# A change to a kernel

A Trainium2 kernel in raw Bass. Each change is traced through the code before it is run; then its result is given, and at the end why.

## The inputs

From the reference program:

~~~python
D_MODEL = 1024
BATCH = 1
SEQ = 256
DEPTH = 2
N_META = 16
N_A = DEPTH // 2
N_B = DEPTH - N_A
N_HEADS = 8
HEAD_DIM = D_MODEL // N_HEADS
D_FF = 2816
CONV_WIDTH = 3
BLOCK = 128
PAD = (-N_META) % BLOCK
LN_EPS = 1e-5
DEEPNORM_ALPHA = (2 * DEPTH) ** 0.25
DEEPNORM_BETA = (8 * DEPTH) ** -0.25
NEG_INF = -1e30
DEPTH_2 = 1
PAD_2 = BLOCK - N_META
EPS = 1e-6
NEG = -1e30
SSD_INNER = 2 * D_MODEL
SSD_HEADDIM = 64
SSD_HEADS = SSD_INNER // SSD_HEADDIM
SSD_GROUPS = 4
SSD_HPG = SSD_HEADS // SSD_GROUPS
SSD_STATE = 128
SSD_CONV = 4
SSD_XBC = SSD_INNER + 2 * SSD_GROUPS * SSD_STATE
ATT_HEADS = 16
ATT_KV_HEADS = 2
ATT_HEADDIM = 64
ATT_GQ = ATT_HEADS // ATT_KV_HEADS
WINDOW = 128
ATT_Q = ATT_HEADS * ATT_HEADDIM
ATT_KV = ATT_KV_HEADS * ATT_HEADDIM
REL_BUCKETS = 32
REL_MAX_DIST = 128
FFN_CONV = 3
N_BRANCH = 2
IN_WIDTHS = (SSD_INNER, SSD_XBC, SSD_HEADS, ATT_Q, ATT_KV, ATT_KV, D_MODEL, D_MODEL)
_drawn_inputs = setup_inputs
def setup_inputs(seed=0):
    out = dict(first_inputs(seed))
    for name, value in second_inputs(seed + 1).items():
        if name != "x":
            out[name + "_2"] = value
    return out
def setup_inputs(seed=0):
    import zlib
    import numpy as np
    out = dict(_drawn_inputs(seed))
    spreads = {}
    factors = {'ssd_conv_b_2': 7.92, 'attn_sinks_2': 8.0, 'gate_b_2': 2.719, 'ffn_conv_b_2': 8.0}
    for name, (base, spread) in spreads.items():
        noise = np.random.default_rng([zlib.crc32(name.encode()), seed]).standard_normal(out[name].shape)
        drawn = base * np.exp(spread * noise) if base else spread * noise
        out[name] = __import__('jax').numpy.asarray(drawn.astype(out[name].dtype))
    for name, factor in factors.items():
        out[name] = (out[name] * factor).astype(out[name].dtype)
    return out
~~~

## The kernel

This version passes the check below. Parts that the changes do not touch are left out, as marked.

~~~python
import math
from contextlib import ExitStack
import numpy as np
import concourse.bass as bass
from concourse import mybir
from concourse.alu_op_type import AluOpType as ALU
F32 = mybir.dt.float32
F32R = mybir.dt.float32r
ACT = mybir.ActivationFunctionType
AX = mybir.AxisListType
T = 272
NMETA = 16
D = 1024
KD = 8
FF = 2816
KF = 22
# ... lines 17 to 25 left out
def constants():
    ident = np.eye(128, dtype=np.float32)
# ... lines 28 to 38 left out
    both = np.concatenate([dm, db])
# ... lines 40 to 42 left out
    return {"c_ident": ident, "c_cm": cm, "c_tri": t432, "c_hot": hot,
            "c_smask": np.ascontiguousarray(smask)}
class Unit:
    def __init__(self, n, src, kg, g, ncol, first, last):
        self.n, self.src, self.kg, self.g, self.ncol = n, src, kg, g, ncol
        self.first, self.last = first, last
        self.step = -(-g // 4)
# ... lines 50 to 55 stand in the diff
        self.joint = joint
        self.after = 0
    def place(self, m):
        return (self.b0, 256 * m) if self.joint else (self.b0 + m, 0)
class Plan:
    def __init__(self):
        self.units, self.groups, self.at = [], {}, {}
        self.rate, self.credit, self.pending = 2, 0.0, 0
        self.ring, self.pair = (0, 2), 0
        self.pool = ()
        self.n_hi = self.n_lo = self.n_lop = self.n_acc = self.n_unit = 0
        self.bank = {}
    def queue(self, n):
# ... lines 69 to 73 left out
    def drain(self, name):
        self.at[name] = self.take(self.pending)
    def run(self, name, n):
        self.at[name] = self.take(n)
    def advance(self, share):
        if not self.pending:
            self.credit = 0.0
            return 0
        self.credit += self.rate * share / 24
        n = 0
        while self.credit >= 1:
# ... lines 85 to 90 stand in the diff
        b0 = self.ring[self.pair] if bank is None else bank
        own = []
# ... lines 93 to 108 stand in the diff
                    point += 2 - part
                    if point < 3 * g:
                        while point * 4 // (3 * g) > done:
                            done += 1
                            u.split_at[part * g + k + 1] = done
                        u.steps[part * g + k] = self.advance((2 - part) * 8 / g)
            self.units.append(u)
            own.append(u)
            if not u.last:
                self.n_unit += 1
            u.done = ("acc", self.n_acc + nch) if u.last else ("unit", self.n_unit)
        banks = [b0 + m for m in range(nch)] if bank is None else [bank]
        G = Group(name, own, nch, b0, self.n_acc, [self.bank.get(b) for b in banks], bank is not None)
        if own[-1].last:
            self.n_acc += nch
            for b, until in zip(banks, free if bank is None else free[1:]):
                self.bank[b] = until
        self.pending += queue
        G.after = self.advance(1)
        self.groups[name] = G
        return G
class Xs:
    def __init__(self, hi, lo, s_hi, s_lo, base, n0, n1, per=1):
        self.hi, self.lo, self.s_hi, self.s_lo, self.base = hi, lo, s_hi, s_lo, base
        self.n0, self.n1, self.per = n0, n1, per
class Side:
    def __init__(self, steps):
        self.steps = steps
    def run(self, n):
        for _ in range(n):
            next(self.steps)
# ... lines 140 to 143 left out
def idle(n):
    for _ in range(n):
        yield
# ... lines 147 to 150 left out
def build(nc, A, out, scratch, ctx):
    def sb(stack, name, shape, dt=F32):
        return stack.enter_context(nc.sbuf_tensor(name, shape, dt))
    def sem(name):
        return ctx.enter_context(nc.semaphore(name))
    NR, NH, LA = 6, 4, 3
    with ExitStack() as st:
        raw = [sb(st, f"raw{i}", [128, 2048]) for i in range(NR)]
    wl = [sb(ctx, f"wl{i}", [128, 2048], F32R) for i in range(NR)]
    wh = [sb(ctx, f"wh{i}", [128, 2048], F32R) for i in range(NH)]
    H = sb(ctx, "H", [128, KD, T])
    XHW, XLW = sb(ctx, "XH", [128, KD, T + 2], F32R), sb(ctx, "XL", [128, KD, T + 2], F32R)
    XH, XL = XHW[:, :, 0:T], XLW[:, :, 0:T]
    PB, GW = sb(ctx, "PB", [128, 8]), sb(ctx, "GW", [128, 16])
    PV = sb(ctx, "PV", [128, 4, 128])
    ident, identR = sb(ctx, "ident", [128, 128]), sb(ctx, "identR", [128, 128], F32R)
    mean1, mean5 = sb(ctx, "mean1", [128, 128]), sb(ctx, "mean5", [128, 128])
    cm, tri = sb(ctx, "cm", [128, T]), sb(ctx, "tri", [128, 432])
    RS, LNV, cc = sb(ctx, "RS", [128, T]), sb(ctx, "LNV", [128, T]), sb(ctx, "cc", [128, 4])
    PS = [ctx.enter_context(nc.psum_tensor(f"ps{i}", [128, 512], F32)) for i in range(8)]
    b1, cstk = ExitStack(), ExitStack()
    WF, FB, RB = sb(b1, "WF", [128, KD, 8]), sb(b1, "FB", [8, 1]), sb(b1, "RB", [32, 16])
# ... lines 173 to 206 left out
    XM, SMK = rf[0:16, 0:1024], rf[0:16, 1024:1024 + WS]
    HOT = SQ[0:32, :, :].rearrange("p a c -> p (a c)")[:, 0:WS]
    GC = CB[1][:, 256:256 + T]
    ffn_memory(2)
    class Softmax:
        def __init__(self, st, name):
            self.SS = [sb(st, f"{name}SS{i}", [128, 432]) for i in range(2)]
            self.P = [sb(st, f"{name}P{i}", [128, 432]) for i in range(3)]
            self.PT0, self.PT1, self.PT2 = (sb(st, f"{name}PT{i}", [128, n]) for i, n in enumerate((T, 256, 128)))
            self.MX, self.NM, self.SM, self.RC = ([sb(st, f"{name}{x}{i}", [128, 3]) for i in range(2)]
                                                  for x in ("MX", "NM", "SM", "RC"))
# ... lines 218 to 236 left out
    with ExitStack() as st:
        ZD, LD, BD = sb(st, "ZD", [32, T]), sb(st, "LD", [32, T]), sb(st, "BD", [32, 512])
        DTA = sb(st, "DTA", [128, 3, 128])
    CST, DCP = PS[6][:, 96:192], PS[6][:, 192:192 + T]
    with ExitStack() as st:
# ... lines 242 to 244 left out
        QR = [sb(st, f"QR{i}", [128, T]) for i in range(8)]
        KK = [sb(st, f"KK{g}", [128, T]) for g in range(2)]
        VV, VN = sb(st, "VV", [128, T]), sb(st, "VN", [128, 3, 128])
        SP = [sb(st, f"SP{i}", [128, 2, 432]) for i in range(2)]
        PT0, PT1, PT2 = (sb(st, f"swPT{i}", [128, 2, n]) for i, n in enumerate((T, 256, 128)))
        MX, NM, SM, RC, ES = (sb(st, f"sw{x}", [128, 2, 3]) for x in ("MX", "NM", "SM", "RC", "ES"))
# ... lines 251 to 264 left out
        SQ3 = SY
    ma.close()
    NO = T - NMETA
    with ExitStack() as st:
# ... lines 269 to 275 stand in the diff
    b2.close()
    s_raw = [sem(f"raw{i}") for i in range(NR)]
    s_x, s_c, s_p, s_f, s_b, s_d, s_out = (sem(f"dma_{n}") for n in ("x", "c", "p", "f", "b", "d", "out"))
    s_hi, s_lo, s_lop = sem("w_hi"), sem("w_lo"), sem("w_lop")
    s_acc, s_unit = sem("acc"), sem("unit")
    s_const, s_idr = sem("const"), sem("idr")
    s_xt, s_pt, s_par = sem("xt"), sem("pt"), sem("par")
    s_xh, s_xl = sem("xh"), sem("xl")
    s_hx, s_h, s_hm, s_h2 = sem("hx"), sem("h"), sem("hm"), sem("h2")
    s_sg, s_hp, s_hh, s_hl = sem("sg"), sem("hp"), sem("hh"), sem("hl")
    s_res, s_ls, s_mu = sem("res"), sem("ls"), sem("mu")
    s_cen, s_sq, s_var = sem("cen"), sem("sq"), sem("var")
    s_lnv, s_rs, s_scl = sem("lnv"), sem("rs"), sem("scl")
    s_fr = sem("fr")
    s_cr = sem("cr")
    s_qa = sem("qa")
    s_ct, s_cu, s_cy, s_cb, s_ch, s_cl = (sem(n) for n in ("ct", "cu", "cy", "cb", "ch", "cl"))
    s_cbz, s_lg, s_sp, s_cum = sem("cbz"), sem("lg"), sem("sp"), sem("cum")
    s_nc, s_nch, s_ncl, s_gt, s_ctt = (sem(n) for n in ("nc", "nch", "ncl", "gt", "ctt"))
    s_mt, s_st, s_smk = sem("mt"), sem("st"), sem("smk")
    s_kq, s_vmz, s_zr, s_vt, s_vm = sem("kq"), sem("vmz"), sem("zr"), sem("vt"), sem("vm")
    s_sc2, s_sc1, s_s2, s_s1 = (sem(n) for n in ("sc2", "sc1", "s2", "s1"))
    s_mx, s_nm, s_ex, s_es, s_sm, s_rc, s_pn = (sem(n) for n in ("mx", "nm", "ex", "es", "sm", "rc", "pn"))
    s_t6, s_p6, s_t7, s_p7, s_av = (sem(n) for n in ("t6", "p6", "t7", "p7", "av"))
    s_oh, s_ol, s_ah, s_al = sem("oh"), sem("ol"), sem("ah"), sem("al")
    s_sq2, s_sum, s_ut = sem("sq2"), sem("sum"), sem("ut")
    s_kz0, s_kz = sem("kz0"), sem("kz")
    s_z2, s_gk, s_gg, s_zs, s_ga = sem("z2"), sem("gk"), sem("gg"), sem("zs"), sem("ga")
    s_dc, s_sp2, s_dt, s_na, s_nega, s_cum2 = (sem(n) for n in ("dc", "sp2", "dt", "na", "nega", "cum2"))
    s_csh, s_csl, s_dT, s_dtt = sem("csh"), sem("csl"), sem("dT"), sem("dtt")
    s_cv, s_ctap, s_th, s_cz = sem("cv"), sem("ctap"), sem("th"), sem("cz")
    s_cb1, s_cbm, s_xt2, s_xd = sem("cb1"), sem("cbm"), sem("xt2"), sem("xd")
    s_eb, s_er, s_ee, s_em, s_y, s_yb, s_yz = (sem(n) for n in ("eb", "er", "ee", "em", "y", "yb", "yz"))
    s_bd, s_b2, s_d2, s_r2, s_x2, s_m2x = (sem(n) for n in ("bd", "b2", "d2", "r2", "x2", "m2x"))
    s_gsq, s_gadd, s_gsum, s_gn, s_yh, s_yl = (sem(n) for n in ("gsq", "gadd", "gsum", "gn", "yh", "yl"))
# ... lines 311 to 323 stand in the diff
    col, nrow, prows = {}, [0] * 4, []
    for t, parts in enumerate(rows):
        for name, how in parts:
            if how is None:
# ... lines 328 to 335 left out
    def pc(key, i):
        t, r0 = col[key]
        return PV[:, t, r0 + i:r0 + i + 1]
# ... lines 339 to 342 left out
    P = Plan()
    def two(s, base):
        return [(s, base + 1), (s, base + 2)]
    def plan_ffn(f, wg, wu, wd):
        P.ring = (0, 2, 4)
# ... lines 348 to 355 left out
        P.ring = (0, 2)
# ... lines 357 to 360 left out
        P.rate, P.credit = 4, 0.01
    def plan_root(i):
        assert P.pending in (10, 47, 19), P.pending
        P.run(("rs", i), 1)
        P.rate, P.credit = 3, 0.0
    P.credit = -6.0
# ... lines 367 to 369 left out
    P.ring = (0, 2, 4)
# ... lines 371 to 389 left out
    P.rate = 24
    plan_kv(0)
    P.drain("kv0")
    P.rate = 6
# ... lines 394 to 400 left out
    P.queue(sum(pipeline_steps(h, 8) for h in (8, 9, 10)))
    P.run("o", 2)
    P.rate, P.credit = 4.3, 0.0
# ... lines 404 to 406 left out
    P.rate, P.credit = 4, 0.0
# ... lines 408 to 410 left out
    P.bank[4], P.bank[5] = (s_s2, 8), (s_s1, 8)
# ... lines 412 to 414 left out
    P.ring = (0, 2, 4)
# ... lines 416 to 420 left out
    P.rate, P.credit = 4.2, 0.0
    for j in range(4):
        P.group(("q2", j), W_IN, KD, Q0 + 256 * j, 2, two(s_cr, 27 + 2 * j))
    P.ring = (0, 2)
    swa_free = P.bank[4], P.bank[5]
    P.queue(6 * 9 + 1)
    P.rate = 5.8
# ... lines 428 to 433 left out
    P.rate, P.pool = 6, (1, 3)
# ... lines 435 to 437 left out
    P.rate = 2
# ... lines 439 to 443 left out
    P.credit, P.rate, P.pool = -1.0, 8, (2,)
    for j in range(8):
        P.group(("xs", j), W_IN, KD, X_0 + 256 * j, 2, two(s_ctap, 6 * (4 + j) + 4))
        if j == 0:
            P.drain("cb")
# ... lines 449 to 453 left out
    P.rate, P.pool = 9, ()
# ... lines 455 to 460 left out
    P.drain("gn")
    P.rate, P.pool = 2, (2,)
    for j in range(4):
        P.group(("ys", j), A["w_ssd_branch_2"][0], 16, 256 * j, 2, two(s_m1, 2 * j))
    for j in range(4):
        P.group(("out2", j), A["w_out_2"][0], KD, 256 * j, 2, two(s_h2, 2 * j), queue=1)
    P.drain("out2")
    P.queue(1)
    P.rate, P.credit = 1.7, 0.0
    P.ring, P.pool = (0, 2, 4), ()
# ... lines 471 to 481 stand in the diff
    x_kv, x_f2 = Xs(KXH, KXL, s_xh, s_xl, 32, 0, T), Xs(XHW, XLW, s_xh, s_xl, 24, NMETA, T + 2)
    x_q, x_f3 = Xs(XH, XL, s_xh, s_xl, 40, NMETA, T), Xs(XHW, XLW, s_xh, s_xl, 48, NMETA, T + 2)
    x_mixu = Xs(UH, UL, s_xh, s_xl, 56, 0, T)
    x_mix, x_mixs = Xs(XH, XL, s_xh, s_xl, 64, 0, T), Xs(XH, XL, s_xh, s_xl, 64, TS, T)
    x_out, x_ff = Xs(XH, XL, s_xh, s_xl, 72, TS, T), Xs(XH, XL, s_xh, s_xl, 88, TS, T)
    x_ffu = Xs(XFH, XFL, s_xh, s_xl, 80, 0, NV)
    var_done = (1, 2, 3, 4, 5, 13)
# ... lines 489 to 495 stand in the diff
        for _ in range(n):
            e.matmul(PS[bank][:, 0:256], x[:, 0:128], x[:, 0:256], start=True, stop=True)
    def pe_mean(e, i, n0):
        mean = PS[7][:, n0:T]
# ... lines 500 to 502 left out
        e.matmul(mean, mean1[:], LNV[:, n0:T], start=True, stop=False)
# ... lines 504 to 506 left out
        e.matmul(mean, mean1[:], R[:, 7, n0:T], start=False, stop=True).then_inc(s_mu, 1)
    def pe_norm(e, i, n0, more=0):
# ... lines 509 to 518 left out
        e.matmul(PS[6][:, n0:T], mean1[:], R[:, 0, n0:T], start=True, stop=True).then_inc(s_var, 1)
# ... lines 520 to 547 left out
    def pe_fa(e, h):
        if h < 8:
# ... lines 550 to 574 left out
            for t, (k0, k1) in enumerate(QT):
                tr = e.transpose(PS[6][0:k1 - k0, 128 * t:128 * t + 128], v[:, k0:k1], ident[:])
# ... lines 577 to 656 left out
        for c0, q0, q1, k1 in ((0, 144, 272, T), (272, 16, 144, 144), (416, 0, 16, 16)):
# ... lines 658 to 684 left out
    def pe_steps(e):
# ... lines 686 to 733 left out
        for t, (k0, k1) in enumerate(QT):
            tr = e.transpose(PS[6][0:k1 - k0, 128 * t:128 * t + 128], VV[:, k0:k1], ident[:])
# ... lines 736 to 740 left out
        for i, (t0, t1) in enumerate(ST):
            tr = e.transpose(PS[6][0:t1 - t0, 32 * i:32 * i + 32], ZD[:, t0:t1], ident[0:32, 0:32])
# ... lines 743 to 776 left out
        for c in range(16):
# ... lines 778 to 787 left out
            for i, (t0, t1) in enumerate(ST):
                tr = e.transpose(PS[6][0:t1 - t0, 128 * i:128 * i + 128], x[:, t0:t1], ident[:])
# ... lines 790 to 820 left out
        for k in range(4):
            if k == 0:
                e.wait_ge(s_qa, 26)
            if k == 2:
                e.wait_ge(s_sq2, 8)
# ... lines 826 to 840 stand in the diff
        for u in G.units:
            h, size = u.n % NH, u.g * u.ncol
            hi = wh[h][:, 0:size].rearrange("p (k c) -> p k c", k=u.g)
            lo = wl[u.n % NR][:, 0:size].rearrange("p (k c) -> p k c", k=u.g)
# ... lines 845 to 852 left out
            for part in range(2):
                for k in range(u.g):
                    kk = u.kg + k
                    if part == 0 and k % u.step == 0:
                        where, count = u.lo[k // u.step]
                        e.wait_ge(s_lop if where == "pool" else s_lo, count)
                    if fresh and part == 0:
                        e.wait_ge(x.s_hi, x.base + x.per * (kk + 1))
                    if fresh and part == 1:
                        e.wait_ge(x.s_lo, x.base + x.per * (kk + 1))
                    xk = (x.lo if part else x.hi)[:, kk, x.n0:x.n1]
                    for m in range(G.nch):
                        b, c0 = G.place(m)
# ... lines 866 to 869 left out
                        mm = e.matmul(o, hi[:, k, c], xk, start=begin, stop=stop)
# ... lines 871 to 877 left out
    def tensor(e):
        side = Side(pe_steps(e))
        def gemms(names, x, fresh=True):
            for i, name in enumerate(names):
                gemm(e, side, name, x, fresh and i == 0)
                side.run(groups[name].after)
# ... lines 884 to 936 left out
        gemms([("bc", j) for j in range(4)], x_mix, False)
        gemms([("xs", 0)], x_mix, False)
        side.run(at["cb"])
        gemms([("xs", j) for j in range(1, 8)], x_mix, False)
        gemms([("gs", j) for j in range(4)] + [("ga", j) for j in (2, 3)], x_mixs, False)
        side.run(at["gn"])
        gemms([("ys", j) for j in range(4)], x_y)
        gemms([("out2", j) for j in range(4)], x_out)
# ... lines 945 to 961 stand in the diff
        t, r0 = col["ln_bias"]
        e.wait_ge(s_ls, 5 * i + 1)
        e.activation(XHW[:, :, T:T + 2], PV[:, t, r0 + 8 * i:r0 + 8 * i + 8].unsqueeze(2).to_broadcast([128, KD, 2]), ACT.Copy)
        for k in range(KD):
            e.wait_ge(s_cen, 5 * i + (1, 2, 3, 3, 4, 4, 5, 5)[k])
            e.activation(XH[:, k, n0:T], XC[:, k, n0:T], ACT.Copy, scale=pc("ln_gain", 8 * i + k)).then_inc(s_xh, 1)
        yield
        for j in range(4):
            w = 1 if j == 0 else 2
            for k in range(2 * j, 2 * j + 2, w):
                e.activation(R[:, k:k + w, n0:T], XC[:, k:k + w, n0:T], ACT.Square).then_inc(s_sq, 1)
# ... lines 973 to 979 left out
        for k in range(KD):
            e.wait_ge(s_scl, 8 * i + k + 1)
            e.activation(H[:, k, n0:T], XC[:, k, n0:T], ACT.Identity, scale=pc("ln_gain", 8 * i + k),
                         bias=pc("ln_bias", 8 * i + k)).then_inc(s_h, 1)
            yield
        if hi is not None:
            for k in range(KD):
                e.activation(hi[:, k, n0:T], XC[:, k, n0:T], ACT.Identity, scale=pc("ln_gain", 8 * i + k),
                             bias=pc("ln_bias", 8 * i + k)).then_inc(s_xh, 1)
                yield
            yield
    def act_norm5(e):
        n0 = NMETA
# ... lines 993 to 1000 left out
        for k in range(KD):
            e.wait_ge(s_scl, 40 + k + 1)
            e.activation(UH[:, k, n0:T], XC[:, k, n0:T], ACT.Identity, scale=GW[:, k:k + 1],
                         bias=GW[:, 8 + k:9 + k]).then_inc(s_xh, 1)
# ... lines 1005 to 1018 left out
    def act_ln(e, i, hi, n0):
# ... lines 1020 to 1034 left out
        if hi is not None:
            for k in range(KD):
                e.wait_ge(s_scl, 8 * i + k + 1)
                e.activation(hi[:, k, n0:T], XC[:, k, n0:T], ACT.Identity, scale=pc("ln_gain", 8 * i + k),
                             bias=pc("ln_bias", 8 * i + k)).then_inc(s_xh, 1)
                yield
        for k in range(KD):
            e.wait_ge(s_scl, 8 * i + k + 1)
            e.activation(H[:, k, n0:T], XC[:, k, n0:T], ACT.Identity, scale=pc("ln_gain", 8 * i + k),
                         bias=pc("ln_bias", 8 * i + k)).then_inc(s_h, 1)
# ... lines 1045 to 1054 left out
        e.activation(tmp, tmp, ACT.Exp, scale=-1.0).then_inc(s, 1)
        yield
        e.wait_ge(s, 3)
        e.activation(tmp, tmp, ACT.Ln, bias=cc[0:n, 2:3]).then_inc(s, 1)
        yield
    COLS = ((416, 432), (272, 416), (0, 272))
# ... lines 1061 to 1241 left out
    def act_heads(e):
# ... lines 1243 to 1288 left out
        for j in range(4):
            e.wait_ge(s_h2, 2 * j + 2)
            if j > 1:
                e.wait_ge(s_qa, 24 + j - 1)
            q = slice(2 * min(j, 1), 2 * min(j, 1) + 2)
# ... lines 1294 to 1312 stand in the diff
                which, count = units[u.n - NH].done
                e.wait_ge(s_acc if which == "acc" else s_unit, count)
        e.activation(wh[u.n % NH][:, c], raw[u.n % NR][:, c], ACT.Copy).then_inc(s_hi, 1)
    def splits(e, side, G, piece, upto=4):
        for u in G.units:
            ahead = units[u.n + LA] if u.n + LA < len(units) else None
            for point in range(2 * u.g):
                if point in u.split_at and ahead and u.split_at[point] < min(upto, ahead.npiece):
# ... lines 1321 to 1323 left out
    def scalar(e):
        side = Side(act_steps(e))
        def group(name):
            splits(e, side, groups[name], high)
            return PS[groups[name].b0], groups[name]
        def take(name, dst, s, m, scale=1.0):
            G = groups[name]
            e.wait_ge(s_acc, G.acc + m + 1)
            e.activation(dst, PS[G.b0 + m][:, 0:dst.shape[-1]], ACT.Copy, scale=scale).then_inc(s, 1)
        def ffn(f, n0):
            def gate(j):
                sg, G = SG[f][j % 2], groups["gate", f, j]
                if f == 0 and j > 1:
                    e.wait_ge(s_hl, 2 * (j - 2) + 2)
                for m in range(2):
                    if f:
                        e.wait_ge(s_fr, 44 * (f - 1) + 4 * j + m + 1)
                        e.activation(sg[:, m, n0:T], sg[:, m, n0:T], ACT.Silu,
                                     bias=PB[:, 4 * (j % 2) + m:4 * (j % 2) + m + 1]).then_inc(s_sg, 1)
# ... lines 1343 to 1365 left out
        def conv4(name, q, dst, free):
# ... lines 1367 to 1370 left out
            for m in range(2):
                e.wait_ge(s_acc, G.acc + m + 1)
                e.activation(dst[m], PS[G.b0 + m][:, 0:T], ACT.Identity, scale=pc("ssd_conv_w_2", 72 + c + m),
                             bias=pc("ssd_conv_b_2", c + m)).then_inc(s_cv, 1)
            side.run(G.after)
        def conv3(name, dst, c, free):
# ... lines 1377 to 1379 left out
            for m in range(2):
# ... lines 1381 to 1383 left out
                e.activation(dst[:, m, :], PS[G.b0 + m][:, 2:2 + NO], ACT.Identity, scale=fw(2, c + m),
                             bias=pc("ffn_conv_b_2", c + m)).then_inc(s_f0, 1)
# ... lines 1386 to 1399 left out
        for j in range(4):
# ... lines 1401 to 1406 left out
            for m in range(2):
                e.wait_ge(s_cr, 6 * j + m + 1)
                e.activation(CT[j % 2][:, m, :], CT[j % 2][:, m, :], ACT.Identity,
                             bias=PB[:, 4 * (j % 2) + m:4 * (j % 2) + m + 1]).then_inc(s_ct, 1)
# ... lines 1411 to 1462 left out
        for j in range(4):
# ... lines 1464 to 1469 left out
            if j == 1:
                for a in range(2):
                    pp = slice(64 * a, 64 * a + 64)
                    e.activation(DC[pp, :], DC2[pp, :].rearrange("p (c a) -> p c a", a=2)[:, :, a], ACT.Copy,
                                 scale=0.5).then_inc(s_dc, 1)
# ... lines 1475 to 1528 left out
        for j in range(4):
            group(("out2", j))
            for m in range(2):
                e.wait_ge(s_h2, 2 * j + m + 1)
                e.activation(XFH[:, 2 * j + m, :], H[:, 2 * j + m, TS:T], ACT.Copy,
                             scale=pc("norm_ffn_w_2", 2 * j + m)).then_inc(s_xh, 1)
            side.run(groups["out2", j].after)
        side.run(at["out2"])
        for j in range(11):
# ... lines 1538 to 1545 left out
            if j == 0:
                for k in range(KD):
                    e.wait_ge(s_ut, 8 + k + 1)
                    e.activation(XH[:, k, TS:T], UT2[:, k, 0:NV], ACT.Copy,
                                 scale=pc("norm_ffn_w_2", k)).then_inc(s_xh, 1)
            side.run(groups["fg", j].after)
            group(("fu", j))
            conv3(("fu", j), UP[j % 2], 2 * j, 88 + 2 * (j - 2) + 2)
            for m in range(2):
                e.wait_ge(s_fm, 2 * j + m + 1)
# ... lines 1556 to 1575 stand in the diff
        for j in range(4):
            w = 1 if j == 0 else 2
            for k in range(2 * j, 2 * j + 2, w):
                e.tensor_tensor(XC[:, k:k + w, n0:T], R[:, k:k + w, n0:T],
                                PS[7][:, n0:T].unsqueeze(1).to_broadcast([128, w, T - n0]),
# ... lines 1581 to 1593 left out
        e.wait_ge(s_rs, i + 1)
        for k in range(KD):
            e.tensor_tensor(XC[:, k, n0:T], XC[:, k, n0:T], RS[:, 0:T - n0], ALU.mult).then_inc(s_scl, 1)
# ... lines 1597 to 1614 left out
        n0, w = NMETA, col["norm_mix_w_2"][1]
# ... lines 1616 to 1856 left out
    def dve_heads(e):
# ... lines 1858 to 1926 left out
        yield
        for j in (1, 2):
            e.wait_ge(s_sq2, 4 + j + 1)
            if j == 2:
# ... lines 1931 to 1937 stand in the diff
            e.wait_ge(s_th, 2 * q + m + 1)
            e.scalar_tensor_tensor(out=dst[m], in0=TH[q % 2][:, m, :], scalar=1.0, in1=dst[m], op0=ALU.add,
                                   op1=ALU.mult).then_inc(s_cz, 1)
    def dve_gn_add(e, g):
        e.wait_ge(s_gsq, g + 1)
        e.tensor_tensor(SY[:, 0:2, :], SY[:, 0:2, :], SY[:, 2:4, :], ALU.add).then_inc(s_gadd, 1)
        e.wait_ge(s_gadd, 2 * g + 1)
        e.tensor_tensor(SY[:, 0, :], SY[:, 0, :], SY[:, 1, :], ALU.add).then_inc(s_gadd, 1)
# ... lines 1946 to 1950 left out
    def dve_gn_low(e, g):
        for k in range(4 * g, 4 * g + 4):
            e.wait_ge(s_yh, k + 1)
            e.scalar_tensor_tensor(out=YL[:, k, :], in0=YB[:, k, :], scalar=pc("ssd_norm_w_2", k),
                                   in1=YH[:, k, :].bitcast(F32), op0=ALU.mult, op1=ALU.subtract).then_inc(s_yl, 1)
    def dve_ssd_y(e, c):
        e.wait_ge(s_y, 2 * c + 2)
        if c == 0:
            e.wait_ge(s_dc, 2)
        e.scalar_tensor_tensor(out=YB[:, c, :], in0=CY[(c // 2) % 4][:, c % 2, TS:T], scalar=DC[:, c:c + 1],
                               in1=PS[7][:, TS:T], op0=ALU.mult, op1=ALU.add).then_inc(s_yb, 1)
# ... lines 1962 to 1968 stand in the diff
    def vector(e):
        side = Side(dve_steps(e))
        def group(name, upto=4):
            splits(e, side, groups[name], low, upto)
            return groups[name]
        def rooted(dst, G, m, p, s):
            n = dst.shape[-1]
            e.tensor_copy(PB[:, p:p + 1], PS[G.b0 + m][:, n:n + 1])
            e.tensor_tensor(dst, PS[G.b0 + m][:, 0:n], RS[:, 0:n], ALU.mult).then_inc(s, 1)
        def ffn(f, n0, h_done):
            def gate(j):
                sg, G = SG[f][j % 2], groups["gate", f, j]
                for m in range(2):
                    e.wait_ge(s_acc, G.acc + m + 1)
                    rooted(sg[:, m, n0:T], G, m, 4 * (j % 2) + m, s_fr)
            for j in range(11):
# ... lines 1985 to 1990 left out
                if late:
                    side.run(G.after)
                    side.run(at["rs", (0, 1, 2, 4)[f]])
                    e.wait_ge(s_rs, (0, 1, 2, 4)[f] + 1)
# ... lines 1995 to 2016 left out
        def residual(names, i, n0, h_done):
            for j, name in enumerate(names):
                G = group(name, (4, 4, 2, 0)[j] if i == 4 else 4)
                for m in range(2):
# ... lines 2021 to 2025 left out
                    b, c0 = G.place(m)
# ... lines 2027 to 2248 left out
        def add_h(G, j, n0):
            for m in range(2):
                k = 2 * j + m
                e.wait_ge(s_acc, G.acc + m + 1)
                e.tensor_tensor(H[:, k, n0:T], H[:, k, n0:T], PS[G.b0 + m][:, 0:T - n0], ALU.add).then_inc(s_h2, 1)
            side.run(G.after)
# ... lines 2255 to 2261 left out
        for j in range(11):
            s = j % 2
            side.run(conv3(("fg", j), 2 * j, GT[s], 22 + 2 * j).after)
            if j == 0:
                for k in range(KD):
                    e.tensor_tensor(UT2[:, k, 0:NV], H[:, k, TS:T], RS[:, 0:NV], ALU.mult).then_inc(s_ut, 1)
# ... lines 2268 to 2274 left out
            for m in range(2):
                k = 2 * j + m
                e.wait_ge(s_hh, 88 + k + 1)
                e.tensor_tensor(FL[:, k, :], UP[s][:, m, :], FH[:, k, :].bitcast(F32), ALU.subtract).then_inc(s_hl, 1)
# ... lines 2279 to 2293 stand in the diff
            e.wait_ge(s_xl, c + 1)
            e.tensor_tensor(H[:, c, :], XH[:, c, :].bitcast(F32), XL[:, c, :].bitcast(F32), ALU.add).then_inc(s_hx, 1)
            yield
        yield from idle(19 + 19 + 28)
# ... lines 2298 to 2309 left out
        for r in range(9):
            yield from idle(3)
            if r < 8:
                P2 = SP[r % 2]
                e.wait_ge(s_rc, 8 + r + 1)
                for q in (2, 1, 0):
                    (c0, c1), n = COLS[q], 16 if q == 0 else 128
                    e.tensor_tensor(P2[0:n, :, c0:c1], P2[0:n, :, c0:c1],
                                    RC[0:n, :, q:q + 1].to_broadcast([n, 2, c1 - c0]), ALU.mult).then_inc(s_pn, 1)
# ... lines 2319 to 2338 left out
            yield from idle((c % 2 == 0 and c < 14) + (c > 6) + (c > 13))
        pool_ssd_y(e, 14)
        yield
        yield
# ... lines 2343 to 2357 stand in the diff
        for q in (2, 1):
            c0, c1 = COLS[q]
            e.tensor_scalar(Pt[:, c0:c1], Pt[:, c0:c1], sm.RC[i][:, q:q + 1], None, ALU.mult).then_inc(s_pn, 1)
    def pool_ssd_y(e, c):
        e.wait_ge(s_yb, c + 1)
        if c == 0:
            e.wait_ge(s_zs, 16)
        e.tensor_tensor(YB[:, c, :], YB[:, c, :], ZS[:, c, :], ALU.mult).then_inc(s_yz, 1)
# ... lines 2366 to 2372 stand in the diff
    def pool(e):
        side = Side(pool_steps(e))
        def group(name):
            splits(e, side, groups[name], low_pool)
            side.run(groups[name].after)
# ... lines 2378 to 2471 left out
        for n in ("ys", "out2"):
            for j in range(4):
                group((n, j))
        side.run(at["out2"])
# ... lines 2476 to 2484 stand in the diff
        e.dma_start(ident[:], A["c_ident"]).then_inc(s_x, 16)
        e.dma_start(X0[:], A["meta"]).then_inc(s_x, 16)
        for u in units:
            if u.n >= NR:
                which, count = units[u.n - NR].done
# ... lines 2490 to 2499 stand in the diff
    block.gpsimd(pool)
    block.scalar(scalar)
    block.vector(vector)
    block.tensor(tensor)
# ... lines 2504 to 2510 left out
    A = {n[3:]: nc.dram_tensor(n, a.shape, mybir.dt.from_np(a.dtype), kind="ExternalInput").ap()
         for n, a in arrays.items()}
# ... lines 2513 to 2517 left out
~~~

## The check

Each version is built for the chip and then run in the instruction-level simulator with its race detector on. The run must end, and the outputs must be finite and agree with the reference within bounds. A version can fail by a data race, a semaphore race, a deadlock, NaN or inf, wrong values, a read of memory that it has not written, or a refusal by the build. The simulator fills memory that was never written with NaN and refuses most reads of bytes that still belong to an earlier tile. The race detector takes semaphore waits and drains, with what follows from them, as order. Queue order serves between TensorE's matmuls and transposes, except in the row-tile case below; on another engine it does not order a compute instruction's write after an earlier compute instruction's read, whatever the distance. It also counts as data races, when nothing orders them, two engines on one PSUM bank and 32-partition quadrant, reads included; two matmuls from different row tiles of one tiling mode into one bank and quadrant; and two Pool instructions in which different Q7 cores both read or both write the same 16 partitions, the cores being counted from each operand's start partition. A wait on an engine's compute instruction covers its earlier compute instructions. Most reads of SBUF or PSUM bytes last written under another tensor's name are refused, padding included.

## Change 1, to the kernel above

~~~diff
--- before.py
+++ after.py
@@ -50,6 +50,13 @@
         self.npiece = -(-g // self.step)
         self.hi, self.lo, self.pool = [], [], ()
         self.steps, self.split_at = [0] * (2 * g), {0: 0}
+        self.cut = [slice(q * self.step * ncol, min(g, (q + 1) * self.step) * ncol) for q in range(self.npiece)]
+class Rows(Unit):
+    def __init__(self, n, src, kg, ncol, last):
+        super().__init__(n, src, kg, 2, ncol, kg == 0, last)
+        self.npiece = 4
+        self.split_at = {q: q for q in range(4)}
+        self.cut = [slice(k * ncol + c, k * ncol + c + ncol // 2) for c in (0, ncol // 2) for k in range(2)]
 class Group:
     def __init__(self, name, units, nch, b0, acc, free, joint):
         self.name, self.units, self.nch, self.b0, self.acc, self.free = name, units, nch, b0, acc, free
@@ -85,6 +92,24 @@
             self.credit -= 1
             n += self.take(1)
         return n
+    def pieces(self, u):
+        u.pool = self.pool
+        for q in range(u.npiece):
+            self.n_hi += 1
+            u.hi.append(self.n_hi)
+            if q in self.pool:
+                self.n_lop += 1
+                u.lo.append(("pool", self.n_lop))
+            else:
+                self.n_lo += 1
+                u.lo.append(("dve", self.n_lo))
+    def rows(self, name, src, kg, nk):
+        u = Rows(len(self.units), src[kg * 128:(kg + 2) * 128, :], kg, src.shape[1], kg + 2 == nk)
+        self.pieces(u)
+        self.n_unit += 1
+        u.done = ("unit", self.n_unit)
+        self.units.append(u)
+        self.groups[name] = Group(name, [u], 0, 6, self.n_acc, [], False)
     def group(self, name, src, nk, c0, nch, free, parts=None, queue=0, bank=None):
         if bank is None:
             self.pair = (self.pair + 1) % len(self.ring)
@@ -93,16 +118,7 @@
         for kg, g in parts or [(kg, min(8, nk - kg)) for kg in range(0, nk, 8)]:
             u = Unit(len(self.units), src[kg * 128:(kg + g) * 128, c0:c0 + 128 * nch], kg, g, 128 * nch,
                      kg == 0, kg + g == nk)
-            u.pool = self.pool
-            for q in range(u.npiece):
-                self.n_hi += 1
-                u.hi.append(self.n_hi)
-                if q in self.pool:
-                    self.n_lop += 1
-                    u.lo.append(("pool", self.n_lop))
-                else:
-                    self.n_lo += 1
-                    u.lo.append(("dve", self.n_lo))
+            self.pieces(u)
             point = done = 0
             for part in range(2):
                 for k in range(g):
@@ -269,7 +285,8 @@
         UT2 = sb(st, "UT2", [128, KD, T])
         FH, FL = sb(st, "FH", [128, KF, NO], F32R), sb(st, "FL", [128, KF, NO], F32R)
         with ExitStack() as st2:
-            OT, FN, SQF = sb(st2, "OT", [128, 2, D]), sb(st2, "FN", [128, 4, NO]), sb(st2, "SQF", [128, 3, NO])
+            OT, WB, SQJ, FS = (sb(st2, n, w) for n, w in (("OT", [128, 2, D]), ("WB", [128, D]), ("SQJ", [128, 512]),
+                                                         ("FS", [128, 8])))
         XFH, XFL = sb(st, "XFH", [128, KD, NV], F32R), sb(st, "XFL", [128, KD, NV], F32R)
         UP = [sb(st, f"UP{i}", [128, 2, NO]) for i in range(2)]
         GT = [sb(st, f"GT{i}", [128, 2, NO]) for i in range(2)]
@@ -311,13 +328,15 @@
     s_vs, s_gl, s_gr = sem("vs"), sem("gl"), sem("gr")
     s_gs2, s_gsg, s_m1, s_m2 = sem("gs2"), sem("gsg"), sem("m1"), sem("m2")
     s_f0, s_ft, s_fs, s_fm = sem("f0"), sem("ft"), sem("fs"), sem("fm")
-    s_lsq, s_lacc, s_fn, s_lt, s_ms, s_oa, s_od = (sem(n) for n in ("lsq", "lacc", "fn", "lt", "ms", "oa", "od"))
+    s_wb = sem("dma_wb")
+    s_fsq, s_fse, s_wm = sem("fsq"), sem("fse"), sem("wm")
+    s_oa, s_od = sem("oa"), sem("od")
     rows = [
         [("ln_gain", "l a (c p) -> (l a c) p"), ("ln_bias", "l a (c p) -> (l a c) p"),
          ("conv_w", "l k (c p) -> (l k c) p"), ("norm_mix_w_2", "l (c p) -> (l c) p")],
         [("ssd_conv_w_2", "l k (c p) -> (l k c) p"), ("ssd_conv_b_2", "l (c p) -> (l c) p"),
          ("norm_ffn_w_2", "l (c p) -> (l c) p")],
-        [("ffn_conv_w_2", None), ("norm_final_w_2", "(c p) -> c p"),
+        [("ffn_conv_w_2", None),
          ("ssd_norm_w_2", "l (c p) -> (l c) p"), ("gate_b_2", "l a (c p) -> (l a c) p")],
         [("ffn_conv_w_2", None), ("ffn_conv_b_2", "l (c p) -> (l c) p")],
     ]
@@ -471,11 +490,12 @@
     for j in range(11):
         P.group(("fg", j), A["w_ffn_in_2"][0], KD, FF + 256 * j, 2, two(s_ft, 8 * j + 2))
         P.group(("fu", j), A["w_ffn_in_2"][0], KD, 256 * j, 2, two(s_ft, 8 * j + 6))
-    P.ring, P.rate = (0, 2), 8
-    for j in range(4):
-        G = P.group(("fd", j), A["w_ffn_out_2"][0], KF, 256 * j, 2, two(s_h2, 8 + 2 * j), queue=4)
-    P.drain("last")
-    stat_bank, stat_free = 2 - G.b0, P.bank[2 - G.b0]
+    assert not P.pending
+    fd_pair = P.ring[(P.pair + 1) % 3]
+    fd_bank, fd_free = (6, 7, fd_pair, fd_pair + 1), (P.bank[fd_pair], P.bank[fd_pair + 1])
+    for j in range(KF // 2):
+        P.rows(("fd", j), A["w_ffn_out_2"][0], 2 * j, KF)
+    fd_acc = P.n_acc
     units, groups, at = P.units, P.groups, P.at
     x_0 = Xs(XH, XL, s_xh, s_xl, 0, 0, T)
     x_conv, x_f1 = Xs(XHW, XLW, s_xh, s_xl, 8, 0, T + 2), Xs(XHW, XLW, s_xh, s_xl, 16, 0, T + 2)
@@ -489,7 +509,6 @@
     x_hid = [Xs(HH[f], HL[f], s_hh, s_hl, 22 * f, n0, T) for f, n0 in enumerate((0, 0, NMETA, NMETA))]
     x_ch, x_o = Xs(CH, CL, s_ch, s_cl, 0, 0, T), Xs(OH, OL, s_oh, s_ol, 0, NMETA, T)
     x_a, x_y = Xs(AH, AL, s_ah, s_al, 0, 0, NV), Xs(YH, YL, s_yh, s_yl, 0, 0, NV)
-    x_fd = Xs(FH, FL, s_hh, s_hl, 88, 0, NO)
     def src3(ps, n, sl=None):
         return ps.rearrange("p (a c) -> p a c", a=n)
     def pe_warm(e, n, x, bank):
@@ -826,15 +845,38 @@
             mm = e.matmul(PS[6][:, 0:NV], mean1[:], SQ3[:, k, :], start=k == 0, stop=k == 3)
         mm.then_inc(s_sum, 1)
         yield
-        for k in range(KD):
-            yield
-            b, i = 4 + k // 2, k % 4
-            e.wait_ge(s_fn, k + 1)
+    def pe_last(e):
+        e.wait_ge(s_rs, 8)
+        e.wait_ge(s_yb, 16)
+        e.wait_ge(s_h2, 8)
+        for t in range(2):
+            for half in range(2):
+                if t:
+                    e.wait_ge(*fd_free[half])
+                for k in range(4):
+                    n0 = NMETA + 128 * t
+                    e.matmul(PS[fd_bank[2 * t + half]][:, 128 * k:128 * k + 128], H[:, 4 * half + k, n0:n0 + 128],
+                             ident[:], is_transpose=True, start=k == 0, stop=False)
+        for j in range(KF // 2):
+            u = groups["fd", j].units[0]
+            hi, lo = wh[u.n % NH], wl[u.n % NR]
             for t in range(2):
-                c0 = 256 * t + 128 * (k % 2)
-                tr = e.transpose(PS[b][:, c0:c0 + 128], FN[:, i, 128 * t:128 * t + 128], ident[:])
-            tr.then_inc(s_lt, 1)
-            yield
+                for half in range(2):
+                    o = PS[fd_bank[2 * t + half]][:]
+                    for k in range(2):
+                        kk, q = u.kg + k, 2 * half + k
+                        if t == 0:
+                            e.wait_ge(s_lo, u.lo[q][1])
+                        if t == 0 and half == 0:
+                            e.wait_ge(s_hl, 88 + kk + 1)
+                        xh, xl = (x[:, kk, 128 * t:128 * t + 128] for x in (FH, FL))
+                        e.matmul(o, xh, hi[:, u.cut[q]], start=False, stop=False)
+                        e.matmul(o, xh, lo[:, u.cut[q]], start=False, stop=False)
+                        mm = e.matmul(o, xl, hi[:, u.cut[q]], start=False, stop=u.last and k == 1)
+                    if u.last:
+                        mm.then_inc(s_acc, 1)
+            if not u.last:
+                mm.then_inc(s_unit, 1)
     def gemm(e, side, name, x, fresh=False):
         G = groups[name]
         N = x.n1 - x.n0
@@ -945,17 +987,7 @@
         side.run(at["out2"])
         for j in range(11):
             gemms([("fg", j), ("fu", j)], x_ff if j > 1 else x_ffu, j in (0, 2))
-        gemms([("fd", j) for j in range(4)], x_fd)
-        side.run(at["last"])
-        e.wait_ge(*stat_free)
-        for t in range(2):
-            q, o = slice(128 * t, 128 * t + 128), PS[stat_bank][:, t:t + 1]
-            e.wait_ge(s_lacc, 5)
-            e.matmul(o, SQF[:, 0, q], mean1[:, 0:1], start=True, stop=False)
-            e.wait_ge(s_lsq, 8)
-            e.matmul(o, SQF[:, 1, q], mean1[:, 0:1], start=False, stop=False)
-            mm = e.matmul(o, SQF[:, 2, q], mean1[:, 0:1], start=False, stop=True)
-        mm.then_inc(s_ms, 1)
+        pe_last(e)
     def act(e, o, i, f, **kw):
         return e.activation(o, i, f, **kw)
     def act_norm(e, i, n0, hi=None):
@@ -1294,19 +1326,8 @@
             e.activation(SQ3[:, q, :], H[:, 2 * j:2 * j + 2, TS:T], ACT.Square).then_inc(s_sq2, 1)
             yield
         yield
-        for k in range(KD):
-            i = 1 + k % 2 if k else 0
-            e.wait_ge(s_h2, 8 + k + 1)
-            if k > 2:
-                e.wait_ge(s_lacc, k - 2)
-            e.activation(SQF[:, i, :], H[:, k, NMETA:T], ACT.Square).then_inc(s_lsq, 1)
-            yield
-            if k > 3:
-                e.wait_ge(s_lt, k - 3)
-            e.activation(FN[:, k % 4, :], H[:, k, NMETA:T], ACT.Copy, scale=pc("norm_final_w_2", k)).then_inc(s_fn, 1)
-            yield
     def high(e, u, q):
-        c = slice(q * u.step * u.ncol, min(u.g, (q + 1) * u.step) * u.ncol)
+        c = u.cut[q]
         if q == 0:
             e.wait_ge(s_raw[u.n % NR], 16 * (u.n // NR + 1))
             if u.n >= NH:
@@ -1556,20 +1577,26 @@
                 e.activation(FH[:, 2 * j + m, :], UP[j % 2][:, m, :], ACT.Copy).then_inc(s_hh, 1)
             side.run(groups["fu", j].after)
         e.preload_act_table_set("natural_log_exp_and_others")
-        for j in range(4):
+        for j in range(KF // 2):
             group(("fd", j))
-            side.run(groups["fd", j].after)
-        side.run(at["last"])
-        e.wait_ge(s_ms, 1)
-        e.activation(LNV[:, 0:2], PS[stat_bank][:, 0:2], ACT.Ln, bias=cc[:, 1:2]).then_inc(s_lnv, 1)
-        e.wait_ge(s_lnv, 9)
-        e.activation(RS[:, 0:2], LNV[:, 0:2], ACT.Exp, scale=-0.5).then_inc(s_rs, 1)
-        e.wait_ge(s_rs, 9)
-        for b in (1, 3):
-            e.wait_ge(s_lt, 2 * b + 2)
-            for t in range(2):
-                e.activation(OT[:, t, 256 * b:256 * b + 256], PS[4 + b][:, 256 * t:256 * t + 256], ACT.Copy,
-                             scale=RS[:, t:t + 1]).then_inc(s_oa, 1)
+        for t in range(2):
+            for half in range(2):
+                n = 2 * t + half
+                e.wait_ge(s_acc, fd_acc + n + 1)
+                e.activation(SQJ[:], PS[fd_bank[n]][:], ACT.Square, accum_out=FS[:, n:n + 1]).then_inc(s_fsq, 1)
+                if half == 0:
+                    e.wait_ge(s_fsq, n + 1)
+                    e.activation(FS[:, 4 + t:5 + t], FS[:, n:n + 1], ACT.Identity, scale=1.0 / D,
+                                 bias=cc[:, 1:2]).then_inc(s_fse, 1)
+            e.wait_ge(s_fsq, 2 * t + 2)
+            e.wait_ge(s_fse, t + 1)
+            e.activation(LNV[:, t:t + 1], FS[:, 2 * t + 1:2 * t + 2], ACT.Ln, scale=1.0 / D,
+                         bias=FS[:, 4 + t:5 + t]).then_inc(s_lnv, 1)
+            e.wait_ge(s_lnv, 9 + t)
+            e.activation(RS[:, t:t + 1], LNV[:, t:t + 1], ACT.Exp, scale=-0.5).then_inc(s_rs, 1)
+            e.wait_ge(s_rs, 9 + t)
+            e.wait_ge(s_wm, t + 1)
+            e.activation(OT[:, t, 0:512], OT[:, t, 0:512], ACT.Copy, scale=RS[:, t:t + 1]).then_inc(s_oa, 1)
     def dve_norm(e, i, n0, lo=None):
         t, r0 = col["ln_bias"]
         e.wait_ge(s_mu, i + 1)
@@ -1931,7 +1958,7 @@
                 e.wait_ge(s_qa, 25)
             e.tensor_tensor(SQ3[:, 0:2, :], SQ3[:, 0:2, :], SQ3[:, 2:4, :], ALU.add).then_inc(s_qa, 1)
             yield
-        yield from idle(1 + 1 + 2 * KD)
+        yield from idle(1 + 1)
     def dve_conv_end(e, q):
         dst = [BC[:, 2 * q + m, :] for m in range(2)] if q < 4 else [CY[(q - 4) % 4][:, m, :] for m in range(2)]
         for m in range(2):
@@ -1962,7 +1989,7 @@
     def low(e, u, q):
         where, count = u.lo[q]
         if where == "dve":
-            c = slice(q * u.step * u.ncol, min(u.g, (q + 1) * u.step) * u.ncol)
+            c = u.cut[q]
             e.wait_ge(s_hi, u.hi[q])
             e.tensor_tensor(wl[u.n % NR][:, c], raw[u.n % NR][:, c], wh[u.n % NH][:, c].bitcast(F32),
                             ALU.subtract).then_inc(s_lo, 1)
@@ -2279,15 +2306,15 @@
             side.run(G.after)
             if j == 0:
                 ff_norm(range(4))
-        for j in range(4):
-            add_h(group(("fd", j)), j, NMETA)
-        side.run(at["last"])
-        e.wait_ge(s_rs, 9)
-        for b in (0, 2):
-            e.wait_ge(s_lt, 2 * b + 2)
-            for t in range(2):
-                e.tensor_scalar(OT[:, t, 256 * b:256 * b + 256], PS[4 + b][:, 256 * t:256 * t + 256], RS[:, t:t + 1],
-                                None, ALU.mult).then_inc(s_od, 1)
+        for j in range(KF // 2):
+            group(("fd", j))
+        e.wait_ge(s_wb, 16)
+        for t in range(2):
+            e.wait_ge(s_fsq, 2 * t + 1)
+            e.tensor_tensor(OT[:, t, 0:512], PS[fd_bank[2 * t]][:], WB[:, 0:512], ALU.mult).then_inc(s_wm, 1)
+            e.wait_ge(s_rs, 9 + t)
+            e.scalar_tensor_tensor(out=OT[:, t, 512:D], in0=PS[fd_bank[2 * t + 1]][:], scalar=RS[:, t:t + 1],
+                                   in1=WB[:, 512:D], op0=ALU.mult, op1=ALU.mult).then_inc(s_od, 1)
     def pool_steps(e):
         yield from idle(4)
         for c in range(KD):
@@ -2343,15 +2370,6 @@
         pool_ssd_y(e, 15)
         yield
         yield from idle(8 + 4 + 1)
-        for k in range(KD):
-            if 0 < k < 6:
-                i = 1 + k % 2
-                e.wait_ge(s_lsq, k + 1)
-                if k > 1:
-                    e.wait_ge(s_lacc, k - 1)
-                e.tensor_tensor(SQF[:, 0, :], SQF[:, 0, :], SQF[:, i, :], ALU.add).then_inc(s_lacc, 1)
-            yield
-            yield
     def pool_normalise(e, sm, h):
         i, Pt = h % 2, sm.P[h % 3]
         e.wait_ge(s_rc, h + 1)
@@ -2366,7 +2384,7 @@
     def low_pool(e, u, q):
         where, count = u.lo[q]
         if where == "pool":
-            c = slice(q * u.step * u.ncol, min(u.g, (q + 1) * u.step) * u.ncol)
+            c = u.cut[q]
             e.wait_ge(s_hi, u.hi[q])
             e.tensor_tensor(wl[u.n % NR][:, c], raw[u.n % NR][:, c], wh[u.n % NH][:, c].bitcast(F32),
                             ALU.subtract).then_inc(s_lop, 1)
@@ -2476,9 +2494,12 @@
         for j in range(11):
             group(("fg", j))
             group(("fu", j))
-        for j in range(4):
+            if j == 2:
+                e.wait_ge(s_acc, groups["fu", 1].acc + 2)
+                nw = A["norm_final_w_2"]
+                e.dma_start(WB[:], bass.AP(tensor=nw.tensor, offset=nw.offset, ap=[[0, 128], [1, D]])).then_inc(s_wb, 16)
+        for j in range(KF // 2):
             group(("fd", j))
-        side.run(at["last"])
     def sync(e):
         e.dma_start(X1[:], A["x"][0, 0:128, :]).then_inc(s_x, 16)
         e.dma_start(X2[:], A["x"][0, 128:256, :]).then_inc(s_x, 16)
@@ -2490,10 +2511,11 @@
                 e.wait_ge(s_acc if which == "acc" else s_unit, count)
             e.dma_start(raw[u.n % NR][:, 0:u.g * u.ncol].rearrange("p (k c) -> p k c", k=u.g),
                         u.src.rearrange("(k p) c -> p k c", p=128)).then_inc(s_raw[u.n % NR], 16)
-        for b in range(4):
-            e.wait_ge(s_oa if b % 2 else s_od, 2 * (b // 2) + 2)
-            e.dma_start(out[0].rearrange("(t p) c -> p t c", p=128)[:, :, 256 * b:256 * b + 256],
-                        OT[:, :, 256 * b:256 * b + 256]).then_inc(s_out, 16)
+        for t in range(2):
+            for half, s in enumerate((s_oa, s_od)):
+                c = slice(512 * half, 512 * half + 512)
+                e.wait_ge(s, t + 1)
+                e.dma_start(out[0, 128 * t:128 * t + 128, c], OT[:, t, c]).then_inc(s_out, 16)
         e.wait_ge(s_out, 64)
     block = ctx.enter_context(nc.Block())
     block.sync(sync)
~~~

### Trace

1. The hunks in order.
- `Unit.cut` holds the slice of each weight piece. `Rows` is a 2-row-block, 1024-column unit with four half-width pieces.
- `Plan.pieces` is factored out of `group`. `Plan.rows` makes a one-unit group with `nch` 0 and `b0` 6.
- SBUF in `st2`: OT, WB, SQJ, FS replace OT, FN, SQF.
- Semaphores: `dma_wb`, `fsq`, `fse`, `wm` are new; `lsq`, `lacc`, `fn`, `lt`, `ms` go.
- `norm_final_w_2` leaves the PV rows.
- The plan gets 11 row groups, `fd_bank`, `fd_free` and `fd_acc`. `x_fd` goes.
- PE: `pe_last` replaces the fd gemms, the final transposes and the statistics matmuls.
- ACT, DVE and Pool: the side steps of the last norm go, and a new tail comes. Pool loads WB. Sync stores in four token/half blocks.

2. Does the cut agree with the loads? Sync loads `u.g * u.ncol` = 2*1024 = 2048 columns, the whole raw slot, from 256 rows as `(k p) c`. The cuts are q0 = 0:512, q1 = 1024:1536, q2 = 512:1024, q3 = 1536:2048, so q = 2*half+k. `pe_last` uses exactly `q = 2 * half + k`. For ordinary units `cut` is the old expression. The indices agree.

3. Are all four pieces made? `splits` visits `range(2 * u.g)` = 0..3, and `split_at = {q: q}` covers them. The first three Rows units are cut ahead of time from fu9, fg10 and fu10 (LA = 3). Those have g = 8, `done` runs to 3, and `ahead.npiece` = 4. Rows `steps` are four zeros and `Group.after` is 0. Lines 1321 to 1323 are left out; only zero counts reach them. Every piece gets made.

4. Slot reuse and counters. `rows` gives `done = ("unit", n_unit)`, and `pe_last` increments s_unit after each unit but the last, which nothing waits on. ACT `high` for fd j+3 waits on unit fd j-1; for fd3 that is fu10's s_acc. PE fd j-1 needs pieces cut at fd j-4, so there is no cycle. The raw and wl slots (NR = 6) are freed by unit n-6, and `low` waits on s_hi, behind the n-4 wait. `P.pool` is `()` by then, so each `u.lo[q]` is a "dve" count, as `e.wait_ge(s_lo, u.lo[q][1])` assumes.

5. Side steps. Sixteen queue entries go (4*4). PE drops 2 yields for each of 8 k, ACT likewise, DVE `2 * KD` idles, Pool 2 for each k: 16 each. Does `assert not P.pending` hold? `P.queue(1)` follows a drain. At rate 1.7, one g = 8 group earns (16+8)*1.7/24 = 1.7, so the single step is taken inside the first fg group. It holds.

6. Are banks 6 and 7 free? Bank 6 last held `PS[6][:, 0:NV]` under s_sum; its use ends in the RS of the ff norm. The old code took 9 as the final RS, so 8 is that norm, and `e.wait_ge(s_rs, 8)` covers the PSUM read. Bank 7 last printed use is `dve_ssd_y`, closed by s_yb 16. Any later group-norm reader precedes YH, hence ys, out2 and `s_h2` 8. These close it.

7. Is fd_pair free? Over ring (0,2,4) the last three groups are fu9, fg10, fu10, so the next pair was last fu9's. Its frees are `two(s_ft, 78)`, that is 79 and 80. `e.wait_ge(*fd_free[half])` waits for the matching half at t = 1. DVE reaches those without anything from `pe_last`.

8. Accumulation after transposes. Into each bank go four fp32 transposes at columns 0, 128, 256, 384, with `start=k == 0`. The Trainium skill's PSUM page says first_mm clears the bits of the whole bank on the 32-partition quadrants that the matmul writes (here all four), a later write without it overwrites where the bit is clear, and an fp32 transpose sets its bits; only 1- and 2-byte transposes never accumulate. So k = 1..3 overwrite their own columns, and the matmuls with `start=False` add onto H transposed. The lhsT is H, [128, 128], rhs is `ident`, and out is tokens by features. H is final, since out2 raises s_h2 to 8. t = 0 takes columns 16..143, t = 1 takes 144..271; FH columns 0..255 are the same tokens.

9. Matmul operands. FH [128, 128] is stationary and a 512-column hi or lo piece is moving, all F32R, filling one bank. The products are xh*hi, xh*lo, xl*hi. The waits on s_hl are 88+kk+1, kk 0 to 21, as before, and DVE raises them in the fg/fu loop. The last unit increments s_acc four times, matching `fd_acc + n + 1`; `rows` never moves n_acc. Agreed.

10. SBUF overlay. `st2` closes before XFH and XFL, so OT (0:8192), WB (to 12288), SQJ (to 14336) and FS lie over XFH/XFL, relative to their base. NV is at least 256, so XFH and XFL together hold at least 16384 bytes and nothing new spills further. WB is loaded early: does it overwrite live XFH or XFL? They serve `x_ffu`, used only for j = 0, 1. Pool waits on `groups["fu", 1].acc + 2`, which covers those matmuls and, through s_xh and s_xl, their writers. Pool low work is empty then, so the wait blocks nothing PE needs. The source AP repeats partition step 0, which the DMA page allows for a source. s_wb 16 is awaited by DVE before reading.

11. The ACT tail. FS columns 0..3 are written by `accum_out` before use. At half 0 ACT waits on s_fsq n+1 (1, then 3), then raises s_fse; Ln waits on s_fsq 2t+2 and s_fse t+1. SQJ rewrites each have an intervening s_fsq wait. The formula is ln(fs1/D + fs0/D + cc), the mean square plus the same epsilon column as before. s_lnv and s_rs go 9, then 10. Earlier users of LNV and RS are ordered by s_rs 8 and by DVE's s_lo and s_hl through PE and s_acc.

12. PSUM readers. DVE reads bank 2t after s_fsq 2t+1, when ACT's Square on it is over; bank 2t+1 after s_rs 9+t, after ACT's s_fsq 2t+2 wait. No bank is shared at one time. Each DVE op has one PSUM tensor input. OT half 0 is written by DVE (s_wm), then scaled by ACT in place after `s_wm` t+1. DVE raises s_wm before its s_rs wait, so no cycle forms. Stores wait on s_oa and s_od t+1; four DMAs make s_out 64.

13. PV rows. Tile 2 shrinks by 8 rows. Lines 328 to 335 and the transposes are left out; `nrow` is kept per tile and tile 3 is a partial tile already (88 rows). The only printed `pc("norm_final_w_2", ...)` is removed. Nothing printed breaks.

14. Weighing. No fault was found. The riskiest new access is the WB load over XFL, closed by `e.wait_ge(s_acc, groups["fu", 1].acc + 2)`; next is accumulation onto transposes, closed by `start=k == 0` and the fp32 bit rule. What remains is risk in unseen lines and builder signatures. The forecast is a pass.

Verdict before the run: it passes the check (chance of passing: 84 in 100).

### Result

The version passed the check. It also gave the right result on a Trainium2 chip.

## Why change 1 passed

A near version failed with a data race:

~~~text
PsumBankConflict: PSUM bank conflict (core 0): Activation READ(ps6) and the earlier DVE READ(ps6) both use PSUM bank 6, partitions 0-31, and nothing orders them: the earlier instruction is DVE instruction #2408 and engine Activation is only synchronized with DVE instructions through #2405.
Prior Instruction I-8850 : DVE TensorTensor wait:S[acc]>=408 out=[dt.float32@OT_set:[[2048, 128], [1, 512]]] in=[dt.float32@ps6_set:[[512, 128], [1, 512]], dt.float32@WB_set:[[1024, 128], [1, 512]]] op=AluOpType.mult  update:S[wm]++1
[cut]
~~~

From that version to this one:

~~~diff
--- before.py
+++ after.py
@@ -1596,6 +1596,6 @@
             e.activation(RS[:, t:t + 1], LNV[:, t:t + 1], ACT.Exp, scale=-0.5).then_inc(s_rs, 1)
             e.wait_ge(s_rs, 9 + t)
-            e.wait_ge(s_wm, 2 * t + 2)
-            e.activation(OT[:, t, 512:D], OT[:, t, 512:D], ACT.Copy, scale=RS[:, t:t + 1]).then_inc(s_oa, 1)
+            e.wait_ge(s_wm, t + 1)
+            e.activation(OT[:, t, 0:512], OT[:, t, 0:512], ACT.Copy, scale=RS[:, t:t + 1]).then_inc(s_oa, 1)
     def dve_norm(e, i, n0, lo=None):
         t, r0 = col["ln_bias"]
@@ -2311,11 +2311,9 @@
         e.wait_ge(s_wb, 16)
         for t in range(2):
-            for half in range(2):
-                n, c = 2 * t + half, slice(512 * half, 512 * half + 512)
-                e.wait_ge(s_acc, fd_acc + n + 1)
-                e.tensor_tensor(OT[:, t, c], PS[fd_bank[n]][:], WB[:, c], ALU.mult).then_inc(s_wm, 1)
-            e.wait_ge(s_wm, 2 * t + 1)
+            e.wait_ge(s_fsq, 2 * t + 1)
+            e.tensor_tensor(OT[:, t, 0:512], PS[fd_bank[2 * t]][:], WB[:, 0:512], ALU.mult).then_inc(s_wm, 1)
             e.wait_ge(s_rs, 9 + t)
-            e.tensor_scalar(OT[:, t, 0:512], OT[:, t, 0:512], RS[:, t:t + 1], None, ALU.mult).then_inc(s_od, 1)
+            e.scalar_tensor_tensor(out=OT[:, t, 512:D], in0=PS[fd_bank[2 * t + 1]][:], scalar=RS[:, t:t + 1],
+                                   in1=WB[:, 512:D], op0=ALU.mult, op1=ALU.mult).then_inc(s_od, 1)
     def pool_steps(e):
         yield from idle(4)
@@ -2515,5 +2513,5 @@
                         u.src.rearrange("(k p) c -> p k c", p=128)).then_inc(s_raw[u.n % NR], 16)
         for t in range(2):
-            for half, s in enumerate((s_od, s_oa)):
+            for half, s in enumerate((s_oa, s_od)):
                 c = slice(512 * half, 512 * half + 512)
                 e.wait_ge(s, t + 1)
~~~

The likeliest place to break was two engines reading one `PS[fd_bank[n]]`: ACT for the squares, DVE for the weighting. The rule that decides it is the check's, and the Trainium skill's PSUM page agrees: two engines on one bank and quadrant must be ordered, reads against reads included.

In this version DVE's first read follows `e.wait_ge(s_fsq, 2 * t + 1)`, raised by ACT's `Square` on that same bank. Its second read follows `e.wait_ge(s_rs, 9 + t)`. ACT raises that count only after its own `e.wait_ge(s_fsq, 2 * t + 2)`, so the Square on bank `2 * t + 1` has ended. ACT's Squares wait on `fd_acc + n + 1`, so the PE writes come before both readers.

The near version shows what these waits prevent. There DVE waited only on `e.wait_ge(s_acc, fd_acc + n + 1)`, the same count that releases ACT's Square. The message names DVE #2408, a TensorTensor of ps6 with WB that waits for acc>=408, against an Activation read of ps6. The Activation is likely the `Square` at n = 0. ACT's `e.wait_ge(s_wm, 2 * t + 2)` stood after its Squares and ordered neither. The second-half bank had the same gap, though the message does not name it. The near version on a chip: not run.

The trace in hindsight. Step 12 decided it: DVE reads bank 2t after `s_fsq` 2t+1, and bank 2t+1 behind `s_rs` 9+t, which follows ACT's `s_fsq` 2t+2 wait. That is the gap in which the near version failed.



Step 13's "88 rows" and its verdict on the PV rows rest on left-out lines. Step 6's account of the last users of banks 6 and 7, and step 3's loop body, rest partly on left-out lines too. The pass settles these for the simulator: no race, stale read or wrong value came from them. The correct run on the chip separately supports adding matmuls onto the fp32 transposes of step 8.

To carry over. When a change lets two engines read the same PSUM result, check that something orders one read after the other, such as a wait on a semaphore raised by the other's read of that bank or by a later compute instruction of that engine; a shared wait on the matmul's semaphore orders neither against the other.
